# A change to a kernel

A Trainium2 kernel in raw Bass. Each change is traced through the code before it is run; then its result is given, and at the end why.

## The inputs

From the reference program:

~~~python
D_MODEL = 1024
BATCH = 1
SEQ = 1024
DEPTH = 1
CHUNK = 64
HEAD_DIM = 64
D_MIX = D_MODEL
ROPE_THETA = 10000.0
NORM_EPS = 1e-6
SUBLN_EPS = 1e-5
NEG_INF = -1e30
SWA_WIDTH = D_MIX // 2
SWA_HEADS = SWA_WIDTH // HEAD_DIM
SWA_KV_HEADS = 2
SWA_GROUP = SWA_HEADS // SWA_KV_HEADS
SWA_WINDOW = 128
SWA_WINDOW_CHUNKS = SWA_WINDOW // CHUNK
DIFF_WIDTH = D_MIX - SWA_WIDTH
DIFF_HEADS = DIFF_WIDTH // (2 * HEAD_DIM)
Q_BLOCK = 128
Q_A = SWA_HEADS * HEAD_DIM
K_A = SWA_KV_HEADS * HEAD_DIM
V_A = SWA_KV_HEADS * HEAD_DIM
G_A = SWA_WIDTH
Q_B = DIFF_HEADS * 2 * HEAD_DIM
K_B = DIFF_HEADS * 2 * HEAD_DIM
V_B = DIFF_HEADS * 2 * HEAD_DIM
G_B = DIFF_WIDTH
IN_COLS = [Q_A, K_A, V_A, G_A, Q_B, K_B, V_B, G_B]
SPLITS = [int(v) for v in np.cumsum(IN_COLS)[:-1]]
D_IN = int(sum(IN_COLS))
kernel_name = "hymba_swa_sink_diffattn_gated_trunk"
_drawn_inputs = setup_inputs
def setup_inputs(seed: int = 0) -> dict:
    key = jax.random.key(seed)
    ks = jax.random.split(key, 12)
    f32 = jnp.float32
    x = jax.random.normal(ks[0], (BATCH, SEQ, D_MODEL), f32)
    norm_w = 1.0 + 0.02 * jax.random.normal(ks[1], (DEPTH, D_MODEL), f32)
    w_in = jax.random.normal(ks[2], (DEPTH, D_MODEL, D_IN), f32) * D_MODEL ** -0.5
    sinks = 0.5 * jax.random.normal(ks[3], (DEPTH, SWA_HEADS), f32)
    lambda_q1 = 0.1 * jax.random.normal(ks[4], (DEPTH, HEAD_DIM), f32)
    lambda_k1 = 0.1 * jax.random.normal(ks[5], (DEPTH, HEAD_DIM), f32)
    lambda_q2 = 0.1 * jax.random.normal(ks[6], (DEPTH, HEAD_DIM), f32)
    lambda_k2 = 0.1 * jax.random.normal(ks[7], (DEPTH, HEAD_DIM), f32)
    subln_w = 1.0 + 0.02 * jax.random.normal(ks[8], (DEPTH, 2 * HEAD_DIM), f32)
    w_o = jax.random.normal(ks[9], (DEPTH, D_MIX, D_MODEL), f32) * D_MIX ** -0.5
    final_norm_w = 1.0 + 0.02 * jax.random.normal(ks[10], (D_MODEL,), f32)
    return {"x": x, "norm_w": norm_w, "w_in": w_in, "sinks": sinks,
            "lambda_q1": lambda_q1, "lambda_k1": lambda_k1,
            "lambda_q2": lambda_q2, "lambda_k2": lambda_k2,
            "subln_w": subln_w, "w_o": w_o, "final_norm_w": final_norm_w}
def setup_inputs(seed=0):
    import zlib
    import numpy as np
    out = dict(_drawn_inputs(seed))
    spreads = {}
    factors = {'norm_w': 3.843,
     'sinks': 64.0,
     'lambda_k1': 5.688,
     'lambda_q2': 6.038,
     'subln_w': 25.096,
     'final_norm_w': 8.493}
    for name, (base, spread) in spreads.items():
        noise = np.random.default_rng([zlib.crc32(name.encode()), seed]).standard_normal(out[name].shape)
        drawn = base * np.exp(spread * noise) if base else spread * noise
        out[name] = __import__('jax').numpy.asarray(drawn.astype(out[name].dtype))
    for name, factor in factors.items():
        out[name] = (out[name] * factor).astype(out[name].dtype)
    return out
~~~

## The kernel

This version passes the check below. Parts that the changes do not touch are left out, as marked.

~~~python
from contextlib import ExitStack
import numpy as np
import concourse.bass as bass
from concourse import mybir
F32 = mybir.dt.float32
F32R = mybir.dt.float32r
ALU = mybir.AluOpType
ACT = mybir.ActivationFunctionType
AX_X = mybir.AxisListType.X
P = 128
S = 1024
D = 1024
HD = 64
KD = D // P
NS = S // P
HALF = 512
NEG = -1e30
CHUNK = 64
NB = 4
SCALE = HD ** -0.5
LAMBDA_INIT = 0.8 - 0.6
NORM_EPS = 1e-6
SUBLN_EPS = 1e-5
QA, KA, VA, GA, QB, KB, VB, GB = 0, 512, 640, 768, 1280, 1792, 2304, 2816
def weight_tiles():
    tiles = [("kb", 0), ("qb", 0), ("vb", 0)]
    for h, beside in zip(range(1, NB), (("va", 0), ("gb", 0), ("gb", 1))):
        tiles += [("kb", h), ("vb", h), ("qb", h), beside]
    tiles += [("qa", t) for t in range(4)] + [("ka", 0), ("gb", 2), ("gb", 3)] + [("ga", t) for t in range(4)]
    return tiles
TILES = weight_tiles()
NT = len(TILES)
STACKED = ("qb", "kb")
PROLOGUE = 4
WA = NB * NS
COLUMNS = {"qa": QA, "ka": KA, "va": VA, "ga": GA, "qb": QB, "kb": KB, "vb": VB, "gb": GB}
def make_plan():
    plan, waiting, unstacked, loads = [], [], [], []
    def project(half, a=0, b=3 * KD):
        plan.append(("proj", half, a, b))
    def evacuate(half):
        for n in loads:
            plan.append(("load", n + 2))
        loads.clear()
        plan.append(("copy", half))
        if half[1] == 1 and half[0] + 2 < NT:
            plan.append(("split", half[0] + 2))
            loads.append(half[0] + 2)
        waiting.append(half)
    def place(keep=0):
        while len(waiting) > keep:
            half = waiting.pop(0)
            plan.append(("place", half))
            if TILES[half[0]][0] in STACKED:
                unstacked.append(half)
    def stack():
        plan.extend(("stack", half) for half in unstacked)
        unstacked.clear()
    def settle(keep=0):
        place(keep)
        stack()
    def attend(w, ahead):
        for v in ahead[:-1]:
            plan.extend(("scores", v, m) for m in range(2) if v < WA or m == v % 2)
            plan.append(("softmax", v))
        for v in ahead[-1:]:
            plan.extend(("scores", v, m) for m in range(2) if v < WA or m == v % 2)
            plan.extend([("softmax", v)] if v < WA else [("values", w), ("softmax", v)])
        if w is not None and (not ahead or ahead[-1] < WA):
            plan.append(("values", w))
# ... lines 71 to 87 left out
        if half == (2, 0):
            attend(None, [0])
    settle()
    fills = []
    for h in range(1, NB):
        n = 3 + 4 * (h - 1)
        fills += [[x] for x in ((n, 0), (n, 1), (n + 1, 0), (n + 1, 1), (n + 2, 0), (n + 3, 0), (n + 2, 1), (n + 3, 1))]
    n = 3 + 4 * (NB - 1)
    fills += [[(n + t, 0), (n + t, 1)] for t in range(4)]
    fills += [[(t, h)] for t in range(n + 4, NT) for h in range(2)]
    steps = WA + 2 * NS
    fills += [[] for _ in range(steps - len(fills))]
    windowed_gates = 0
    for w in range(steps):
        fill = fills[w]
        if fill:
            project(fill[0])
            evacuate(fill[0])
        plan += [("turns", w)]
        stack()
        attend(w, [v for v in ([w + 1] if w < WA - 1 else [w + 1, w + 2] if w == WA - 1 else [w + 2]) if v < steps])
        place()
        if len(fill) == 2:
            project(fill[1])
            evacuate(fill[1])
            stack()
            place()
        if not fill and w >= WA:
            done = sum(st[0] == "split" for st in plan)
            for n in range(done, min(done + 2, NT + KD)):
                plan += [("split", n), ("load", n + 2)]
            ready = (w - WA + 1) // 2
            plan += [("gate", i) for i in range(windowed_gates, min(windowed_gates + 2, ready))]
            windowed_gates = min(windowed_gates + 2, ready)
    plan += [("gate", i) for i in range(windowed_gates, NS)]
    done = sum(st[0] == "split" for st in plan)
    for n in range(done, NT + KD):
        plan += [("split", n), ("load", n + 2)]
    plan += [("msplit", 0), ("msplit", 1)]
    for i in range(NS):
        plan += [("out", i), ("result", i)]
        plan += [("msplit", i + 2)] if i + 2 < NS else []
    return plan
PLAN = make_plan()
def build(nc, x, norm_w, w_in, sinks, lq1, lk1, lq2, lk2, subln_w, w_o, final_w, cos_t, sin_t, out):
    x_rows = x.rearrange("b (i p) d -> p (b i) d", p=P)
    out_rows = out.rearrange("b (i p) d -> p (b i) d", p=P)
    w_cols = w_in.rearrange("l (k p) c -> p (l k) c", p=P)
    with ExitStack() as ctx:
        def keep(name, shape, dt=F32):
            return ctx.enter_context(nc.sbuf_tensor(name, shape, dt))
        ident = keep("ident", [P, P])
        w_raw = keep("w_raw", [P, 2, KD, P])
# ... lines 141 to 162 left out
        with ExitStack() as early:
            def first(name, shape, dt=F32):
                return early.enter_context(nc.sbuf_tensor(name, shape, dt))
# ... lines 166 to 175 left out
            xT_hi = first("xT_hi", [P, KD, S], F32R)
            xT_lo = first("xT_lo", [P, KD, S], F32R)
        with ExitStack() as tail:
            def last_of(name, shape, dt=F32):
                return tail.enter_context(nc.sbuf_tensor(name, shape, dt))
            ka = last_of("ka", [P, 2, S])
            mixA = last_of("mixA", [P, 4, S])
            gA = last_of("gA", [P, 4, S])
            mix_hi = last_of("mix_hi", [P, 2, KD, P], F32R)
            mix_lo = last_of("mix_lo", [P, 2, KD, P], F32R)
            x_again = last_of("x_again", [P, 2, D])
            y = last_of("y", [P, 2, D])
            res = last_of("res", [P, 2, D])
            fin_w = last_of("fin_w", [P, D])
            unused = last_of("unused", [P, D])
            wo_hi = last_of("wo_hi", [P, KD, D], F32R)
            wo_lo = last_of("wo_lo", [P, KD, D], F32R)
        x_in = o_b[:].rearrange("p h i e -> p (h i e)").rearrange("p (b d) -> p b d", d=D)
        mixB = o_b[:].rearrange("p h i e -> p h (i e)")
        norm_row = at[:, 1, :]
        at_a = at[:].rearrange("p b (h k) -> p b h k", h=4)
        pr_a = pr[:].rearrange("p b (h k) -> p b h k", h=4)
        def psum(name, shape):
            return ctx.enter_context(nc.psum_tensor(name, shape, F32))
        pS = psum("pS", [P, 2, 1024])
        pT = psum("pT", [P, 2, HALF])
# ... lines 202 to 204 left out
        def sem(name):
            return ctx.enter_context(nc.semaphore(name))
# ... lines 207 to 215 left out
        x_norm = sem("x_norm")
        turn_ok = sem("turn_ok")
        turn_act = sem("turn_act")
        turn_dve = sem("turn_dve")
        xhi_ok = sem("xhi_ok")
        w_in_s = [sem(f"w_in{b}") for b in range(2)]
        w_hi_ok = sem("w_hi_ok")
        w_lo_ok = sem("w_lo_ok")
        proj_ok = sem("proj_ok")
        copy_ok = sem("copy_ok")
        gate_ok = sem("gate_ok")
        swap_s = [sem(f"swap{b}") for b in range(2)]
        rope_mul = sem("rope_mul")
# ... lines 229 to 233 left out
        scores_ok = [sem(f"scores_ok{m}") for m in range(2)]
        max_ok = [sem(f"max_ok{m}") for m in range(2)]
        exp_ok = [sem(f"exp_ok{m}") for m in range(2)]
        esink_ok = sem("esink_ok")
        at_ok = sem("at_ok")
        av_ok = sem("av_ok")
# ... lines 240 to 244 left out
        mhi_ok = sem("mhi_ok")
        mlo_ok = sem("mlo_ok")
        out_ok = sem("out_ok")
        y_ok = sem("y_ok")
# ... lines 249 to 253 left out
        stored = [sem(f"stored{b}") for b in range(2)]
        dve_chain = sem("dve_chain")
        pool_chain = sem("pool_chain")
        projs = [st[1] for st in PLAN if st[0] == "copy"]
        kind_of = [TILES[t][0] for t, _ in projs]
        number = {ph: n for n, ph in enumerate(projs)}
        n_attention = max(n for n, ph in enumerate(projs) if PLAN.index(("copy", ph)) < PLAN.index(("values", WA + 2 * NS - 1)))
        def count(n, kinds):
            return sum(k in kinds for k in kind_of[:n])
        ROTARY, VALUE, GATE = ("qa", "ka", "qb", "kb"), ("va", "vb"), ("ga", "gb")
        def bank_no(n):
            return n % 4 if n < PROLOGUE or n > n_attention else 4
        def bank(n):
            b = bank_no(n)
            return pP[:, :] if b == 4 else pS[:, b // 2, (b % 2) * HALF:(b % 2 + 1) * HALF]
        turns = []
        for st in PLAN:
            if st[0] == "xturn":
# ... lines 272 to 281 left out
        att_turns = [t for t in turns if t[0] == "a"]
        att_no = {t: n for n, t in enumerate(att_turns)}
        def turns_of(w):
            return [t for t in att_turns if t[1] == w]
        def turns_read(n, kinds):
            return sum(t[0] in kinds for t in turns[:n + 1])
        def wait_bank_free(pe, n):
            earlier = [j for j in range(n) if bank_no(j) == bank_no(n)]
            if earlier:
                pe.wait_ge(copy_ok, earlier[-1] + 1)
                if kind_of[earlier[-1]] in GATE:
                    pe.wait_ge(gate_ok, count(earlier[-1] + 1, GATE))
            if n > n_attention:
                pe.wait_ge(exp_ok[bank_no(n) // 2], WA + NS)
        def wait_stage_free(eng, n):
            if n < 2:
                return
            if kind_of[n - 2] == "gb":
                eng.wait_ge(turn_dve, turns_read(turn_no[("o", projs[n - 2])], ("x", "o")))
            elif kind_of[n - 2] == "ga":
                eng.wait_ge(gate_ok, count(n - 1, GATE))
            elif kind_of[n - 2] in VALUE:
                eng.wait_ge(turn_ok, turn_no[("v", projs[n - 2])] + 1)
            elif kind_of[n - 2] in STACKED:
                eng.wait_ge(stack_s[n % 2], stacked(n - 2))
            else:
                eng.wait_ge(rope_ok, count(n - 1, ROTARY))
        def swaps(n):
            return 64 * sum(kind_of[j] in ROTARY for j in range(n % 2, n + 1, 2))
        def stacked(n):
            return 16 * sum({"kb": 4, "qb": 8}.get(kind_of[j], 0) for j in range(n % 2, n + 1, 2))
        def tile_done(kind, j, half=1):
            return number[(TILES.index((kind, j)), half)] + 1
        def o_visit(w):
            return w // 4 if w < WA else NS + w - WA
        def visit(w):
            return w if w < WA else WA + (w - WA) // 2
        def o_stat(stat, v):
            return stat[:, 2 + v // 2, 4 * (v % 2):4 * (v % 2) + 4]
        def columns_a(i):
            return (P, P) if i == 0 else (CHUNK, P + CHUNK)
        block = ctx.enter_context(nc.Block())
        @block.sync
        def _(sp):
            def load_w(n):
                if n >= NT + KD:
                    return
                if n >= 2:
                    sp.wait_ge(w_hi_ok, n - 1)
                    sp.wait_ge(w_lo_ok, n - 1)
                b = n % 2
                if n >= NT:
                    e = n - NT
                    dst = w_raw[:, b].rearrange("p k c -> p (k c)")
                    for g in range(2):
                        r = g * 4 * HD + e * HD if e < 4 else e * P + g * HD
                        sp.dma_start(dst[g * HD:(g + 1) * HD], w_o[0, r:r + HD, :]).then_inc(w_in_s[b], 16)
                    return
                kind, j = TILES[n]
                for g in range(2):
                    if kind in ("qa", "ga"):
                        c = COLUMNS[kind] + g * 4 * HD + j * HD
                        sp.dma_start(w_raw[:, b, :, g * HD:(g + 1) * HD], w_cols[:, :, c:c + HD]).then_inc(w_in_s[b], 16)
                    else:
                        c = COLUMNS[kind] + j * P
                        k = slice(g * KD // 2, (g + 1) * KD // 2)
                        sp.dma_start(w_raw[:, b, k, :], w_cols[:, k, c:c + P]).then_inc(w_in_s[b], 16)
            sp.dma_start(x_in[:, 0, :], x_rows[:, 0, :]).then_inc(x_in_s[0], 16)
            sp.dma_start(norm_row, norm_w[0:1, :].broadcast_to([P, D])).then_inc(norm_in, 16)
            for b in range(1, 4):
                sp.dma_start(x_in[:, b, :], x_rows[:, b, :]).then_inc(x_in_s[b], 16)
            load_w(0)
            load_w(1)
            for dst, src in ((lam_in[:, 0], lq1[0:1, :].broadcast_to([P, HD])),
# ... lines 356 to 359 left out
                             (sink[:], sinks[0:1, :].broadcast_to([P, 8]))):
                sp.dma_start(dst, src).then_inc(const_in, 16)
            sp.dma_start(cos[:], cos_t).then_inc(table_in, 16)
            sp.dma_start(sin[:], sin_t).then_inc(table_in, 16)
# ... lines 364 to 416 left out
        def _(pe):
            def turn(t, blocks):
                n = turn_no[t]
                if n >= 2 and turns[n - 2][0] in ("x", "o"):
                    pe.wait_ge(turn_dve, turns_read(n - 2, ("x", "o")))
                elif n >= 2:
                    pe.wait_ge(turn_act, turns_read(n - 2, ("a", "v")))
                for k, src in enumerate(blocks):
                    tr = pe.transpose(pT[:, n % 2, k * P:(k + 1) * P], src, ident[:])
                tr.then_inc(turn_ok, 1)
            pe.wait_ge(const_ok, 1)
            for st in PLAN:
# ... lines 429 to 482 left out
                        pe.wait_ge(rope_ok, count(tile_done("ka", 0), ROTARY))
# ... lines 484 to 499 left out
                if st[0] == "values":
# ... lines 501 to 503 left out
                    for t in turns_of(w):
                        pe.wait_ge(turn_act, turns_read(turn_no[t], ("a", "v")))
                        src = aT[:, att_no[t] % 2, :]
                        if w < WA:
                            h, i = w // NS, w % NS
                            if i in (0, 4) and t[2] == 0:
                                v = ("v", (TILES.index(("vb", h)), i // 4))
                                pe.wait_ge(turn_act, turns_read(turn_no[v], ("a", "v")))
                            for k in range(4 * t[2], min(4 * t[2] + 4, i + 1)):
                                mm = pe.matmul(pO[:, (i % 4) * P:(i % 4 + 1) * P], src[:, (k % 4) * P:(k % 4 + 1) * P],
                                               vb[:, h % 2, k, :], start=(k == 0), stop=(k == i))
                        else:
                            i = (w - WA) // 2
                            if i == 0:
                                v = ("v", (TILES.index(("va", 0)), 1))
                                pe.wait_ge(turn_act, turns_read(turn_no[v], ("a", "v")))
                            k = i - len(turns_of(w)) + 1 + t[2]
                            mm = pe.matmul(pO[:, :], va[:, k, :], src, start=(t is turns_of(w)[0]),
                                           stop=(t is turns_of(w)[-1]))
                        mm.then_inc(av_ok, 1)
                if st[0] == "out":
                    i = st[1]
                    b = i % 2
                    if i == 0:
                        for m in range(2):
                            pe.wait_ge(exp_ok[m], WA + NS)
                        pe.wait_ge(w_hi_ok, NT + KD)
                        pe.wait_ge(w_lo_ok, NT + KD)
                    if i >= 2:
                        pe.wait_ge(y_ok, i - 1)
                    pe.wait_ge(mlo_ok, i + 1)
                    for c in range(2):
                        cols = slice(c * HALF, (c + 1) * HALF)
                        for q in range(3 * KD):
                            k, part = q // 3, q % 3
                            mm = pe.matmul(pS[:, b, cols], (mix_hi, mix_hi, mix_lo)[part][:, b, k, :],
                                           (wo_hi, wo_lo, wo_hi)[part][:, k, cols], start=(q == 0), stop=(q == 3 * KD - 1))
                    mm.then_inc(out_ok, 1)
        @block.scalar
        def _(act):
            def copy(out_, in_, scale=1.0):
                return nc.scalar.activation(out_, in_, ACT.Copy, scale=scale)
            for st in PLAN:
                if st[0] == "lambda":
                    act.wait_ge(lam_dot, 2)
                    nc.scalar.activation(lam_s[:, 2:4], lam_s[:, 0:2], ACT.Exp).then_inc(lam_exp, 1)
                if st[0] == "xsquare":
                    s = st[1]
                    act.wait_ge(x_in_s[s % 4], 16 * (s // 4 + 1))
                    if s:
                        act.wait_ge(x_ss, s)
                    nc.scalar.activation(pr[:, 0, :], x_in[:, s % 4, :], ACT.Square,
                                         accum_out=ss[:, 0, s:s + 1]).then_inc(x_ss, 1)
                if st[0] == "xturn":
                    s = st[1]
                    for r in range(2):
                        n = turn_no[("x", s, r)]
                        act.wait_ge(turn_ok, n + 1)
                        copy(xT_hi[:, 4 * r:4 * r + 4, s * P:(s + 1) * P],
                             pT[:, n % 2, :].rearrange("p (k s) -> p k s", k=4)).then_inc(xhi_ok, 1)
                if st[0] == "split":
                    n = st[1]
                    act.wait_ge(w_in_s[n % 2], 32 * (n // 2 + 1))
                    if n < NT:
                        if n >= 2:
                            act.wait_ge(proj_ok, number[(n - 2, 1)] + 1)
                        copy(w_hi[:, n % 2], w_raw[:, n % 2]).then_inc(w_hi_ok, 1)
                    else:
                        if n == NT:
                            act.wait_ge(proj_ok, len(projs))
                        copy(wo_hi[:, n - NT, :], w_raw[:, n % 2].rearrange("p k c -> p (k c)")).then_inc(w_hi_ok, 1)
                if st[0] == "copy":
                    n = number[st[1]]
                    act.wait_ge(proj_ok, n + 1)
                    wait_stage_free(act, n)
                    if kind_of[n] in GATE:
                        nc.scalar.activation(raw[:, n % 2, :], bank(n), ACT.Tanh, scale=0.5).then_inc(copy_ok, 1)
                    else:
                        copy(raw[:, n % 2, :], bank(n), SCALE if kind_of[n][0] == "q" else 1.0).then_inc(copy_ok, 1)
                if st[0] == "stack":
                    n = number[st[1]]
                    act.wait_ge(rope_ok, count(n + 1, ROTARY))
                    copy(swp[:, n % 2, :].bitcast(F32R), raw[:, n % 2, :]).then_inc(stack_hi, 1)
                if st[0] == "place" and TILES[st[1][0]][0] in VALUE:
                    n = turn_no[("v", st[1])]
                    (t, half), j = st[1], TILES[st[1][0]][1]
                    act.wait_ge(turn_ok, n + 1)
                    if TILES[t][0] == "vb":
                        if j >= 2:
                            act.wait_ge(av_ok, sum(x_[1] < NS * (j - 1) for x_ in att_turns))
                        dst = vb[:, j % 2, 4 * half:4 * half + 4, :]
                    else:
                        dst = va[:, 4 * half:4 * half + 4, :]
                    copy(dst, pT[:, n % 2, :].rearrange("p (k s) -> p k s", k=4)).then_inc(turn_act, 1)
                if st[0] == "softmax":
                    w = st[1]
# ... lines 600 to 617 left out
                if st[0] == "turns":
                    for t in turns_of(st[1]):
                        n, a = turn_no[t], att_no[t]
                        act.wait_ge(turn_ok, n + 1)
                        if a >= 2:
                            act.wait_ge(av_ok, a - 1)
                        width = P * min(4, st[1] % NS + 1 - 4 * t[2]) if st[1] < WA else HALF
                        copy(aT[:, a % 2, 0:width], pT[:, n % 2, 0:width]).then_inc(turn_act, 1)
                if st[0] == "values":
                    w = st[1]
                    if w >= WA or w % 4 == 3:
                        act.wait_ge(av_ok, att_no[turns_of(w)[-1]] + 1)
                    if w < WA and w % 4 == 3:
                        h, i = w // NS, w % NS
                        if w >= 7:
                            act.wait_ge(o_ss, w // 4)
                        nc.scalar.activation(o_sq[:], pO[:].rearrange("p (k e) -> p k e", k=4), ACT.Square)
                        copy(o_b[:, h, i - 3:i + 1, :], pO[:].rearrange("p (k e) -> p k e", k=4)).then_inc(o_copied, 1)
                    if w >= WA:
                        i, r = (w - WA) // 2, slice((w % 2) * HD, (w % 2 + 1) * HD)
                        copy(mixA[r, :, i * P:(i + 1) * P], pO[r, :].rearrange("p (k e) -> p k e", k=4)).then_inc(o_copied, 1)
                if st[0] == "msplit":
                    i = st[1]
                    if i == 0:
                        act.wait_ge(av_ok, len(att_turns))
                        act.wait_ge(turn_dve, turns_read(len(turns) - 1, ("x", "o")))
                    act.wait_ge(mixa_ok, i + 1)
                    if i >= 2:
                        act.wait_ge(out_ok, i - 1)
                    copy(mix_hi[:, i % 2, 0:4, :], mixA[:, :, i * P:(i + 1) * P])
                    copy(mix_hi[:, i % 2, 4:8, :], mixB[:, :, i * P:(i + 1) * P]).then_inc(mhi_ok, 1)
                if st[0] == "result":
                    i = st[1]
                    act.wait_ge(y_ok, i + 1)
                    if i >= 2:
                        act.wait_ge(stored[i % 2], 16 * (i // 2))
                    nc.scalar.activation(res[:, i % 2, :], y[:, i % 2, :], ACT.Square,
                                         accum_out=ss[:, 1, i:i + 1]).then_inc(y_ss, 1)
        @block.vector
        def _(dve):
            chain = [0]
            def link(ins):
                chain[0] += 1
                ins.then_inc(dve_chain, 1)
                dve.wait_ge(dve_chain, chain[0])
            for st in PLAN:
# ... lines 664 to 706 left out
                if st[0] == "place":
# ... lines 708 to 727 left out
                    if kind == "gb":
                        tn = turn_no[("o", st[1])]
                        dve.wait_ge(turn_ok, tn + 1)
                        dve.wait_ge(gate_ok, count(n + 1, GATE))
                        nc.vector.scalar_tensor_tensor(out=mixB[:, j, frames], in0=pT[:, tn % 2, :], scalar=sub_ws[:, 0:1],
                                                       in1=swp[:, n % 2, :], op0=ALU.mult,
                                                       op1=ALU.mult).then_inc(turn_dve, 1)
                if st[0] == "stack":
                    n = number[st[1]]
                    dve.wait_ge(stack_hi, count(n + 1, STACKED))
                    nc.vector.tensor_tensor(raw[:, n % 2, :].bitcast(F32R), raw[:, n % 2, :], swp[:, n % 2, :],
                                            ALU.subtract).then_inc(stack_lo, 1)
                if st[0] == "gate":
                    i = st[1]
                    dve.wait_ge(o_copied, NS + 2 * i + 2)
                    dve.wait_ge(gate_ok, count(len(projs), GATE))
                    rows = mixA[:, :, i * P:(i + 1) * P]
                    nc.vector.scalar_tensor_tensor(out=rows, in0=rows, scalar=0.5, in1=gA[:, :, i * P:(i + 1) * P],
                                                   op0=ALU.mult, op1=ALU.mult).then_inc(mixa_ok, 1)
                if st[0] == "softmax" and st[1] < WA:
                    w = st[1]
                    keys = (w % NS + 1) * P
                    for m in range(2):
                        dve.wait_ge(scores_ok[m], w + 1)
                        link(nc.vector.memset(pS[0:CHUNK, m, keys - CHUNK:keys], NEG))
                        nc.vector.tensor_reduce(nmax[:, m, 0:1], pS[:, m, 0:keys], AX_X, ALU.max,
                                                negate=True).then_inc(max_ok[m], 1)
                    for m in range(2):
                        dve.wait_ge(exp_ok[m], w + 1)
                    link(nc.vector.reciprocal(rinv[:, :, 0:1], rsum[:, :, 0:1]))
                    link(nc.vector.tensor_scalar(rinv[:, 1, 1:2], rinv[:, 1, 0:1], neg_lam[:, 0:1], None, ALU.mult))
# ... lines 759 to 761 left out
                    nc.vector.scalar_tensor_tensor(out=at[:, w % 2, 0:keys], in0=pr[:, 0, 0:keys], scalar=rinv[:, 0, 0:1],
                                                   in1=pr[:, 1, 0:keys], op0=ALU.mult, op1=ALU.add).then_inc(at_ok, 1)
                if st[0] == "softmax" and st[1] >= WA:
                    w = st[1]
# ... lines 766 to 773 left out
                    nc.vector.tensor_tensor(esink[:, 0, :], nmax[:, m, :], neg_sink[:, 4 * m:4 * m + 4],
                                            ALU.subtract).then_inc(max_ok[m], 1)
                    dve.wait_ge(exp_ok[m], visit(w) + 1)
                    dve.wait_ge(esink_ok, w - WA + 1)
                    link(nc.vector.tensor_tensor(rsum[:, m, :], rsum[:, m, :], esink[:, 1, :], ALU.add))
# ... lines 779 to 784 left out
                if st[0] == "values" and st[1] < WA and st[1] % 4 == 3:
                    v = o_visit(st[1])
                    dve.wait_ge(o_copied, v + 1)
                    nc.vector.tensor_reduce(o_stat(ss, v), o_sq[:], AX_X, ALU.add).then_inc(o_ss, 1)
                if st[0] == "values" and st[1] % 4 == 0 and 4 <= st[1] <= WA:
                    v = o_visit(st[1]) - 1 if st[1] < WA else NS - 1
                    dve.wait_ge(o_rstd, v + 1)
                    rows = o_b[:, v // 2, 4 * (v % 2):4 * (v % 2) + 4, :]
                    nc.vector.tensor_tensor(rows, rows, o_stat(rstd, v).unsqueeze(2).broadcast_to([P, 4, P]),
                                            ALU.mult).then_inc(o_norm, 1)
                if st[0] == "msplit":
                    i = st[1]
                    dve.wait_ge(mhi_ok, i + 1)
                    for g, mix in enumerate((mixA, mixB)):
                        lo = nc.vector.tensor_tensor(mix_lo[:, i % 2, 4 * g:4 * g + 4, :], mix[:, :, i * P:(i + 1) * P],
                                                     mix_hi[:, i % 2, 4 * g:4 * g + 4, :].bitcast(F32), ALU.subtract)
                    lo.then_inc(mlo_ok, 1)
                if st[0] == "result":
                    i = st[1]
                    b = i % 2
                    if i == 0:
                        dve.wait_ge(fin_in, 16)
                    dve.wait_ge(out_ok, i + 1)
                    dve.wait_ge(x_again_s[b], 16 * (i // 2 + 1))
                    nc.vector.tensor_tensor(y[:, b, :], pS[:, b, :], x_again[:, b, :], ALU.add).then_inc(y_ok, 1)
                    dve.wait_ge(y_rstd, i + 1)
                    nc.vector.scalar_tensor_tensor(out=res[:, b, :], in0=y[:, b, :], scalar=rstd[:, 1, i:i + 1],
                                                   in1=fin_w[:], op0=ALU.mult, op1=ALU.mult).then_inc(res_ok, 1)
        @block.gpsimd
        def _(pool):
            chain = [0]
            def link(ins):
                chain[0] += 1
                ins.then_inc(pool_chain, 1)
                pool.wait_ge(pool_chain, chain[0])
            def inverse_root(stat, sums, scale, eps, done):
                mean, root = stat
                link(nc.gpsimd.tensor_scalar(mean, sums, scale, eps, ALU.mult, ALU.add))
                nc.gpsimd.tensor_tensor(root, mean, minus_half[:, 0:root.shape[1]], ALU.pow).then_inc(done, 1)
            link(nc.gpsimd.memset(minus_half[:], -0.5))
            link(nc.gpsimd.memset(ident[:], 0.0))
            nc.gpsimd.affine_select(out=ident[:], in_=ident[:], compare_op=ALU.not_equal, fill=1.0, base=0,
                                    pattern=[[-1, P]], channel_multiplier=1).then_inc(const_ok, 1)
            for st in PLAN:
                if st[0] == "xnorm":
                    s = st[1]
                    pool.wait_ge(x_ss, s + 1)
                    inverse_root((ms[:, 0, s:s + 1], rstd[:, 0, s:s + 1]), ss[:, 0, s:s + 1], 1.0 / D, NORM_EPS, x_rstd)
                if st[0] == "split" and st[1] >= NT:
                    n = st[1]
                    pool.wait_ge(w_hi_ok, n + 1)
                    nc.gpsimd.tensor_tensor(wo_lo[:, n - NT, :], w_raw[:, n % 2].rearrange("p k c -> p (k c)"),
                                            wo_hi[:, n - NT, :].bitcast(F32), ALU.subtract).then_inc(w_lo_ok, 1)
                if st[0] == "copy" and TILES[st[1][0]][0] in ROTARY:
                    n = number[st[1]]
                    half = st[1][1]
                    frames = slice(half * HALF, (half + 1) * HALF)
                    if n == 0:
                        pool.wait_ge(table_in, 32)
                    pool.wait_ge(swap_s[n % 2], swaps(n))
                    nc.gpsimd.tensor_tensor(swp[:, n % 2, :], swp[:, n % 2, :], sin[:, frames],
                                            ALU.mult).then_inc(rope_mul, 1)
                if st == ("values", 3 * NS - 1):
                    for m in range(2):
                        pool.wait_ge(scores_ok[m], 3 * NS)
                    nc.gpsimd.memset(ka[:], 0.0).then_inc(ka_zero, 1)
                if st[0] == "values" and st[1] < WA and st[1] % 4 == 3:
                    v = o_visit(st[1])
                    pool.wait_ge(o_ss, v + 1)
                    inverse_root((o_stat(ms, v), o_stat(rstd, v)), o_stat(ss, v), 1.0 / P, SUBLN_EPS, o_rstd)
                if st[0] == "result":
                    i = st[1]
                    pool.wait_ge(y_ss, i + 1)
                    inverse_root((ms[:, 1, i:i + 1], rstd[:, 1, i:i + 1]), ss[:, 1, i:i + 1], 1.0 / D, NORM_EPS, y_rstd)
def rotary_tables():
    inv_freq = (1.0 / (np.float32(10000.0) ** (np.arange(0, HD, 2, dtype=np.float32) / np.float32(HD)))).astype(np.float32)
    freqs = np.arange(S, dtype=np.float32)[None, :] * inv_freq[:, None]
    c, s = np.cos(freqs.astype(np.float64)), np.sin(freqs.astype(np.float64))
    return (np.concatenate([c, c] * 2).astype(np.float32), np.concatenate([-s, s] * 2).astype(np.float32))
_INS = ["x", "norm_w", "w_in", "sinks", "lambda_q1", "lambda_k1", "lambda_q2", "lambda_k2", "subln_w", "w_o",
        "final_norm_w"]
def kernel(**inputs):
# ... lines 867 to 871 left out
    for name, a in [(n, inputs[n]) for n in _INS] + [("cos", cos_t), ("sin", sin_t)]:
        arrays[f"in_{name}"] = np.ascontiguousarray(a)
        args.append(nc.dram_tensor(f"in_{name}", arrays[f"in_{name}"].shape, F32, kind="ExternalInput").ap())
    args.append(nc.dram_tensor("out", (1, S, D), F32, kind="ExternalOutput").ap())
# ... lines 876 to 879 left out
~~~

## The check

Each version is built for the chip and then run in the instruction-level simulator with its race detector on. The run must end, and the outputs must be finite and agree with the reference within bounds. A version can fail by a data race, a semaphore race, a deadlock, NaN or inf, wrong values, a read of memory that it has not written, or a refusal by the build. The simulator fills memory that was never written with NaN and refuses most reads of bytes that still belong to an earlier tile.

## Change 1, to the kernel above

~~~diff
--- before.py
+++ after.py
@@ -24,9 +24,10 @@
 QA, KA, VA, GA, QB, KB, VB, GB = 0, 512, 640, 768, 1280, 1792, 2304, 2816
 def weight_tiles():
     tiles = [("kb", 0), ("qb", 0), ("vb", 0)]
-    for h, beside in zip(range(1, NB), (("va", 0), ("gb", 0), ("gb", 1))):
+    for h, beside in zip(range(1, NB), (("va", 0), ("qa", 0), ("qa", 1))):
         tiles += [("kb", h), ("vb", h), ("qb", h), beside]
-    tiles += [("qa", t) for t in range(4)] + [("ka", 0), ("gb", 2), ("gb", 3)] + [("ga", t) for t in range(4)]
+    tiles += [("qa", 2), ("qa", 3), ("ka", 0), ("gb", 0)] + [("ga", t) for t in range(4)]
+    tiles += [("gb", h) for h in range(1, NB)]
     return tiles
 TILES = weight_tiles()
 NT = len(TILES)
@@ -91,42 +92,34 @@
     fills = []
     for h in range(1, NB):
         n = 3 + 4 * (h - 1)
-        fills += [[x] for x in ((n, 0), (n, 1), (n + 1, 0), (n + 1, 1), (n + 2, 0), (n + 3, 0), (n + 2, 1), (n + 3, 1))]
-    n = 3 + 4 * (NB - 1)
-    fills += [[(n + t, 0), (n + t, 1)] for t in range(4)]
-    fills += [[(t, h)] for t in range(n + 4, NT) for h in range(2)]
+        fills += [(n, 0), (n, 1), (n + 1, 0), (n + 1, 1), (n + 2, 0), (n + 3, 0), (n + 2, 1), (n + 3, 1)]
+    fills += [(t, h) for t in range(3 + 4 * (NB - 1), NT) for h in range(2)]
     steps = WA + 2 * NS
-    fills += [[] for _ in range(steps - len(fills))]
     windowed_gates = 0
     for w in range(steps):
-        fill = fills[w]
-        if fill:
-            project(fill[0])
-            evacuate(fill[0])
+        if w < len(fills):
+            project(fills[w])
+            evacuate(fills[w])
         plan += [("turns", w)]
         stack()
         attend(w, [v for v in ([w + 1] if w < WA - 1 else [w + 1, w + 2] if w == WA - 1 else [w + 2]) if v < steps])
         place()
-        if len(fill) == 2:
-            project(fill[1])
-            evacuate(fill[1])
-            stack()
-            place()
-        if not fill and w >= WA:
-            done = sum(st[0] == "split" for st in plan)
-            for n in range(done, min(done + 2, NT + KD)):
-                plan += [("split", n), ("load", n + 2)]
-            ready = (w - WA + 1) // 2
-            plan += [("gate", i) for i in range(windowed_gates, min(windowed_gates + 2, ready))]
-            windowed_gates = min(windowed_gates + 2, ready)
+        if w == len(fills) - 1:
+            plan += [("load", n) for n in range(NT + 2, NT + KD)]
+            plan += [("split", NT), ("split", NT + 1)]
+        if w >= len(fills) - 6:
+            ready = min((w - WA + 1) // 2, windowed_gates + 2)
+            plan += [("gate", i) for i in range(windowed_gates, ready)]
+            windowed_gates = ready
+    plan += [("msplit", 0), ("msplit", 1)]
+    plan += [("split", NT + 2), ("split", NT + 3)]
     plan += [("gate", i) for i in range(windowed_gates, NS)]
-    done = sum(st[0] == "split" for st in plan)
-    for n in range(done, NT + KD):
-        plan += [("split", n), ("load", n + 2)]
-    plan += [("msplit", 0), ("msplit", 1)]
-    for i in range(NS):
-        plan += [("out", i), ("result", i)]
-        plan += [("msplit", i + 2)] if i + 2 < NS else []
+    plan += [("msplit", 2)]
+    plan += [("split", NT + e) for e in range(4, KD)]
+    plan += [("out", 0, 2), ("result", 0), ("msplit", 3), ("result", 1), ("msplit", 4)]
+    for i in range(2, NS):
+        plan += [("out", i, 1), ("result", i)]
+        plan += [("msplit", i + 3)] if i + 3 < NS else []
     return plan
 PLAN = make_plan()
 def build(nc, x, norm_w, w_in, sinks, lq1, lk1, lq2, lk2, subln_w, w_o, final_w, cos_t, sin_t, out):
@@ -179,17 +172,20 @@
             def last_of(name, shape, dt=F32):
                 return tail.enter_context(nc.sbuf_tensor(name, shape, dt))
             ka = last_of("ka", [P, 2, S])
+            _mix_place = last_of("mix_place", [P, 2, 2, KD, P])
+            gA = last_of("gA", [P, 4, S])
             mixA = last_of("mixA", [P, 4, S])
-            gA = last_of("gA", [P, 4, S])
-            mix_hi = last_of("mix_hi", [P, 2, KD, P], F32R)
-            mix_lo = last_of("mix_lo", [P, 2, KD, P], F32R)
             x_again = last_of("x_again", [P, 2, D])
             y = last_of("y", [P, 2, D])
             res = last_of("res", [P, 2, D])
             fin_w = last_of("fin_w", [P, D])
-            unused = last_of("unused", [P, D])
+            _sin_place = last_of("sin_place", [P, D])
             wo_hi = last_of("wo_hi", [P, KD, D], F32R)
+            with nc.sbuf_tensor("wo_in", [P, KD, D], F32) as wo_in:
+                pass
             wo_lo = last_of("wo_lo", [P, KD, D], F32R)
+        with ExitStack() as last:
+            mix_parts = last.enter_context(nc.sbuf_tensor("mix_parts", [P, 3, 2, KD, P], F32R))
         x_in = o_b[:].rearrange("p h i e -> p (h i e)").rearrange("p (b d) -> p b d", d=D)
         mixB = o_b[:].rearrange("p h i e -> p h (i e)")
         norm_row = at[:, 1, :]
@@ -219,6 +215,7 @@
         turn_dve = sem("turn_dve")
         xhi_ok = sem("xhi_ok")
         w_in_s = [sem(f"w_in{b}") for b in range(2)]
+        wo_in_s = [sem(f"wo_in{e}") for e in range(KD)]
         w_hi_ok = sem("w_hi_ok")
         w_lo_ok = sem("w_lo_ok")
         proj_ok = sem("proj_ok")
@@ -257,12 +254,11 @@
         projs = [st[1] for st in PLAN if st[0] == "copy"]
         kind_of = [TILES[t][0] for t, _ in projs]
         number = {ph: n for n, ph in enumerate(projs)}
-        n_attention = max(n for n, ph in enumerate(projs) if PLAN.index(("copy", ph)) < PLAN.index(("values", WA + 2 * NS - 1)))
         def count(n, kinds):
             return sum(k in kinds for k in kind_of[:n])
         ROTARY, VALUE, GATE = ("qa", "ka", "qb", "kb"), ("va", "vb"), ("ga", "gb")
         def bank_no(n):
-            return n % 4 if n < PROLOGUE or n > n_attention else 4
+            return n % 4 if n < PROLOGUE else 4
         def bank(n):
             b = bank_no(n)
             return pP[:, :] if b == 4 else pS[:, b // 2, (b % 2) * HALF:(b % 2 + 1) * HALF]
@@ -291,8 +287,6 @@
                 pe.wait_ge(copy_ok, earlier[-1] + 1)
                 if kind_of[earlier[-1]] in GATE:
                     pe.wait_ge(gate_ok, count(earlier[-1] + 1, GATE))
-            if n > n_attention:
-                pe.wait_ge(exp_ok[bank_no(n) // 2], WA + NS)
         def wait_stage_free(eng, n):
             if n < 2:
                 return
@@ -318,24 +312,30 @@
             return w if w < WA else WA + (w - WA) // 2
         def o_stat(stat, v):
             return stat[:, 2 + v // 2, 4 * (v % 2):4 * (v % 2) + 4]
+        def wo_raw(e):
+            return w_raw[:, (NT + e) % 2].rearrange("p k c -> p (k c)") if e < 2 else wo_in[:, e, :]
+        def mix_part(i):
+            return (i + 1) % 3
+        def out_banks(i):
+            return pT[:].rearrange("p b c -> p (b c)") if i % 3 == 2 else pS[:, i % 3, :]
         def columns_a(i):
             return (P, P) if i == 0 else (CHUNK, P + CHUNK)
         block = ctx.enter_context(nc.Block())
         @block.sync
         def _(sp):
             def load_w(n):
-                if n >= NT + KD:
-                    return
-                if n >= 2:
+                if n == NT + 2:
+                    sp.wait_ge(proj_ok, len(projs))
+                if 2 <= n < NT + 2:
                     sp.wait_ge(w_hi_ok, n - 1)
                     sp.wait_ge(w_lo_ok, n - 1)
                 b = n % 2
                 if n >= NT:
                     e = n - NT
-                    dst = w_raw[:, b].rearrange("p k c -> p (k c)")
+                    dst = wo_raw(e)
                     for g in range(2):
                         r = g * 4 * HD + e * HD if e < 4 else e * P + g * HD
-                        sp.dma_start(dst[g * HD:(g + 1) * HD], w_o[0, r:r + HD, :]).then_inc(w_in_s[b], 16)
+                        sp.dma_start(dst[g * HD:(g + 1) * HD], w_o[0, r:r + HD, :]).then_inc(wo_in_s[e], 16)
                     return
                 kind, j = TILES[n]
                 for g in range(2):
@@ -522,23 +522,30 @@
                                            stop=(t is turns_of(w)[-1]))
                         mm.then_inc(av_ok, 1)
                 if st[0] == "out":
-                    i = st[1]
-                    b = i % 2
-                    if i == 0:
-                        for m in range(2):
-                            pe.wait_ge(exp_ok[m], WA + NS)
-                        pe.wait_ge(w_hi_ok, NT + KD)
-                        pe.wait_ge(w_lo_ok, NT + KD)
-                    if i >= 2:
-                        pe.wait_ge(y_ok, i - 1)
-                    pe.wait_ge(mlo_ok, i + 1)
-                    for c in range(2):
-                        cols = slice(c * HALF, (c + 1) * HALF)
-                        for q in range(3 * KD):
-                            k, part = q // 3, q % 3
-                            mm = pe.matmul(pS[:, b, cols], (mix_hi, mix_hi, mix_lo)[part][:, b, k, :],
-                                           (wo_hi, wo_lo, wo_hi)[part][:, k, cols], start=(q == 0), stop=(q == 3 * KD - 1))
-                    mm.then_inc(out_ok, 1)
+                    blocks = range(st[1], st[1] + st[2])
+                    for i in blocks:
+                        if i < 2:
+                            pe.wait_ge(exp_ok[i], WA + NS)
+                        elif i == 2:
+                            pe.wait_ge(turn_act, turns_read(len(turns) - 1, ("a", "v")))
+                            pe.wait_ge(turn_dve, turns_read(len(turns) - 1, ("x", "o")))
+                        else:
+                            pe.wait_ge(y_ok, i - 2)
+                        pe.wait_ge(mlo_ok, i + 1)
+                    for k in range(KD):
+                        if st[1] == 0:
+                            pe.wait_ge(w_hi_ok, NT + k + 1)
+                            pe.wait_ge(w_lo_ok, NT + k + 1)
+                        for i in blocks:
+                            mix_hi, mix_lo = mix_parts[:, mix_part(i), 0, k, :], mix_parts[:, mix_part(i), 1, k, :]
+                            for c in range(2):
+                                cols = slice(c * HALF, (c + 1) * HALF)
+                                for mix, wo in ((mix_hi, wo_hi), (mix_hi, wo_lo), (mix_lo, wo_hi)):
+                                    mm = pe.matmul(out_banks(i)[:, cols], mix, wo[:, k, cols],
+                                                   start=(k == 0 and mix is mix_hi and wo is wo_hi),
+                                                   stop=(k == KD - 1 and mix is mix_lo))
+                            if k == KD - 1:
+                                mm.then_inc(out_ok, 1)
         @block.scalar
         def _(act):
             def copy(out_, in_, scale=1.0):
@@ -563,15 +570,16 @@
                              pT[:, n % 2, :].rearrange("p (k s) -> p k s", k=4)).then_inc(xhi_ok, 1)
                 if st[0] == "split":
                     n = st[1]
-                    act.wait_ge(w_in_s[n % 2], 32 * (n // 2 + 1))
                     if n < NT:
+                        act.wait_ge(w_in_s[n % 2], 32 * (n // 2 + 1))
                         if n >= 2:
                             act.wait_ge(proj_ok, number[(n - 2, 1)] + 1)
                         copy(w_hi[:, n % 2], w_raw[:, n % 2]).then_inc(w_hi_ok, 1)
                     else:
+                        act.wait_ge(wo_in_s[n - NT], 32)
                         if n == NT:
                             act.wait_ge(proj_ok, len(projs))
-                        copy(wo_hi[:, n - NT, :], w_raw[:, n % 2].rearrange("p k c -> p (k c)")).then_inc(w_hi_ok, 1)
+                        copy(wo_hi[:, n - NT, :], wo_raw(n - NT)).then_inc(w_hi_ok, 1)
                 if st[0] == "copy":
                     n = number[st[1]]
                     act.wait_ge(proj_ok, n + 1)
@@ -638,14 +646,16 @@
                         copy(mixA[r, :, i * P:(i + 1) * P], pO[r, :].rearrange("p (k e) -> p k e", k=4)).then_inc(o_copied, 1)
                 if st[0] == "msplit":
                     i = st[1]
+                    if i == 2:
+                        for m in range(2):
+                            act.wait_ge(scores_ok[m], WA + NS)
                     if i == 0:
-                        act.wait_ge(av_ok, len(att_turns))
                         act.wait_ge(turn_dve, turns_read(len(turns) - 1, ("x", "o")))
                     act.wait_ge(mixa_ok, i + 1)
-                    if i >= 2:
-                        act.wait_ge(out_ok, i - 1)
-                    copy(mix_hi[:, i % 2, 0:4, :], mixA[:, :, i * P:(i + 1) * P])
-                    copy(mix_hi[:, i % 2, 4:8, :], mixB[:, :, i * P:(i + 1) * P]).then_inc(mhi_ok, 1)
+                    if i >= 3:
+                        act.wait_ge(out_ok, i - 2)
+                    copy(mix_parts[:, mix_part(i), 0, 0:4, :], mixA[:, :, i * P:(i + 1) * P])
+                    copy(mix_parts[:, mix_part(i), 0, 4:8, :], mixB[:, :, i * P:(i + 1) * P]).then_inc(mhi_ok, 1)
                 if st[0] == "result":
                     i = st[1]
                     act.wait_ge(y_ok, i + 1)
@@ -740,7 +750,7 @@
                 if st[0] == "gate":
                     i = st[1]
                     dve.wait_ge(o_copied, NS + 2 * i + 2)
-                    dve.wait_ge(gate_ok, count(len(projs), GATE))
+                    dve.wait_ge(gate_ok, count(tile_done("ga", 3), GATE))
                     rows = mixA[:, :, i * P:(i + 1) * P]
                     nc.vector.scalar_tensor_tensor(out=rows, in0=rows, scalar=0.5, in1=gA[:, :, i * P:(i + 1) * P],
                                                    op0=ALU.mult, op1=ALU.mult).then_inc(mixa_ok, 1)
@@ -796,8 +806,8 @@
                     i = st[1]
                     dve.wait_ge(mhi_ok, i + 1)
                     for g, mix in enumerate((mixA, mixB)):
-                        lo = nc.vector.tensor_tensor(mix_lo[:, i % 2, 4 * g:4 * g + 4, :], mix[:, :, i * P:(i + 1) * P],
-                                                     mix_hi[:, i % 2, 4 * g:4 * g + 4, :].bitcast(F32), ALU.subtract)
+                        hi, lo_ = (mix_parts[:, mix_part(i), part, 4 * g:4 * g + 4, :] for part in range(2))
+                        lo = nc.vector.tensor_tensor(lo_, mix[:, :, i * P:(i + 1) * P], hi.bitcast(F32), ALU.subtract)
                     lo.then_inc(mlo_ok, 1)
                 if st[0] == "result":
                     i = st[1]
@@ -806,7 +816,7 @@
                         dve.wait_ge(fin_in, 16)
                     dve.wait_ge(out_ok, i + 1)
                     dve.wait_ge(x_again_s[b], 16 * (i // 2 + 1))
-                    nc.vector.tensor_tensor(y[:, b, :], pS[:, b, :], x_again[:, b, :], ALU.add).then_inc(y_ok, 1)
+                    nc.vector.tensor_tensor(y[:, b, :], out_banks(i), x_again[:, b, :], ALU.add).then_inc(y_ok, 1)
                     dve.wait_ge(y_rstd, i + 1)
                     nc.vector.scalar_tensor_tensor(out=res[:, b, :], in0=y[:, b, :], scalar=rstd[:, 1, i:i + 1],
                                                    in1=fin_w[:], op0=ALU.mult, op1=ALU.mult).then_inc(res_ok, 1)
@@ -833,7 +843,7 @@
                 if st[0] == "split" and st[1] >= NT:
                     n = st[1]
                     pool.wait_ge(w_hi_ok, n + 1)
-                    nc.gpsimd.tensor_tensor(wo_lo[:, n - NT, :], w_raw[:, n % 2].rearrange("p k c -> p (k c)"),
+                    nc.gpsimd.tensor_tensor(wo_lo[:, n - NT, :], wo_raw(n - NT),
                                             wo_hi[:, n - NT, :].bitcast(F32), ALU.subtract).then_inc(w_lo_ok, 1)
                 if st[0] == "copy" and TILES[st[1][0]][0] in ROTARY:
                     n = number[st[1]]
~~~

### Trace

1. Hunks in order.
- `weight_tiles`: `qa` 0,1 move beside heads 2,3; `gb` 1..3 go last.
- `make_plan`: one half per visit; new places for `load`, `split`, `gate`, `msplit`, `out`.
- Tail layout: `mix_place`, `gA`, `mixA` reordered; `wo_in` opened and closed before `wo_lo`; `mix_parts` on a new stack.
- Semaphores: eight `wo_in_s`.
- Banks: `n_attention` and its `exp_ok` wait removed; late projections use `pP`.
- Helpers `wo_raw`, `mix_part`, `out_banks`; `load_w` waits.
- PE `out`: k outer, up to two blocks, third accumulator in `pT`.
- ScalarE `split`, `msplit`; VectorE `gate`, `msplit`, `result`; GpSimd `split` source.

2. Tile order. Indices: 0-2 head 0; 3-6 kb1, vb1, qb1, va; 7-10 kb2, vb2, qb2, qa0; 11-14 kb3, vb3, qb3, qa1; 15,16 qa2, qa3; 17 ka; 18 gb0; 19-22 ga; 23-25 gb1..3. `NT`=26, as before. `fills` has 24 + 22 = 46 entries against 48 steps, so `w < len(fills)` guards 46 and 47. Does every windowed operand precede its use? `ka` is filled at w=28,29; scores of visit 32 are issued at w=31. The printed wait `count(tile_done("ka", 0), ROTARY)` covers all `qa` halves, since all four are before `ka`. Closed. `va` is unmoved.

3. Is `ka` moved in time? It was at fills 28,29 as tile 19, and is there as tile 17. Its zeroing is tied to `("values", 23)`. No change. `qa` 0, however, is placed at w=13..15, formerly w=24. Its destination is in left-out lines; no tail tensor named in the diff holds `qa`. That cannot be decided further.

4. Interleaved stages at w=12..15: qb half 0, qa half 0, qb half 1, qa half 1. Can stage n%2 be overwritten before its stack? qb half 0 stacks at w+1, after the other parity's evacuation, and the next same-parity copy is at w+2. `wait_stage_free` then waits `stack_s[n % 2]` at `stacked(n - 2)`; for a `qa` predecessor it waits `rope_ok` at `count(n - 1, ROTARY)`, which includes n-2. Safe and without a cycle.

5. Weight loads. After (23,1) comes `("split", 25)`, with `load(27)` emitted at (24,0). So loads 26 and 27 are issued by `evacuate`. `range(NT + 2, NT + KD)` covers 28..33 at w=45. All eight output blocks load once. `wo_in_s[e]` gets two increments of 16; ScalarE waits 32, with one semaphore per block, so no other DMA can meet the wait. Blocks 0,1 land in `w_raw` after `w_hi_ok` and `w_lo_ok` reach n-1.

6. Do blocks 2..7 land on live bytes? SP waits `proj_ok` at `len(projs)` at load 28, before all six. The final projection is already issued at w=45, so SP does not block its own producer. `wo_in` is freed before `wo_lo` is allocated, both 32 KiB, so `wo_in[:, e]` and `wo_lo[:, e]` coincide. ScalarE reads block e into `wo_hi` and increments `w_hi_ok`; GpSimd waits `w_hi_ok` at n+1 and subtracts elementwise in place. Splits of e=0,1 write only their own rows. PE waits `w_lo_ok` at NT+k+1 before reading. No other block's rows are touched.

7. Tail bytes. Old prefix: 8+16+16+8+8+8+8+8+4+4 = 88 KiB. New: 8+16+16+16+8+8+8+4+4 = 88 KiB. So `x_again` onward and `wo_hi` keep their addresses; `gA` stays at 24 KiB; `mixA` moves from 8 to 40 KiB, the old mix bytes. `mix_parts` is 3·2·8·128·4 = 24576 B, exactly `ka` + `mix_place`.

8. Is `mixA` at 40-56 KiB safe when first written at w=32? Formerly those bytes were first written after all attention. Their early owner is in left-out lines 166-175. An operand dead after head 3 is covered by `av_ok` through visit 32; `w_hi` or another operand still live in windowed work could be a race. Undecided; it is the largest risk.

9. `mix_parts` slots. Block 0 uses part 1 (8-16 KiB), block 1 part 2 (16-24), block 2 part 0 (0-8, over `ka`). Before block 2 ScalarE waits `scores_ok[m]` at WA+NS for both m, so PE has finished with `ka`. Before block 0 it waits `turn_dve` for the final `("o", ...)` turn, issued on PE after the last projection; that is later than every differential matmul. The removed `av_ok` wait protected nothing printed here. Slot reuse: block 3 uses part 1 and waits `out_ok` at 1, block 4 part 2 waits 2, block 7 part 2 waits 5, the readers of block 4 included. VectorE's low part follows `mhi_ok`.

10. Gates. w=40: `min(4, 2)`=2, gates 0,1. w=41: gates 2,3. w=42: gate 4; w=43: gate 5; w=45: gate 6; w=47: gate 7. Gate 7 waits `o_copied` at 24, produced by `("values", 47)`, already in the plan. Gate 6 needs values 45, also present. The new wait `tile_done("ga", 3)` is met by w=39; all of `ga` is done, and `gb` does not write `gA`. At the end, `msplit` 0 and 1 need gates 0 and 1 only; ScalarE cannot stall.

11. `gb` writes `mixB` in place. Could the last head be unnormalised? Head 3's final rows are normalised at w=32; `gb` 3 runs at w=44,45. `msplit` waits all of `turn_dve`. Ordered.

12. PSUM. Late projections use `pP`, guarded by `copy_ok` and `gate_ok` of the previous one. Output blocks 0,1 use `pS[:, 0]` and `pS[:, 1]` after `exp_ok[i]` at 40. Block 2 uses `pT` after both turn counters. Block 3 waits `y_ok` 1, block 5 waits 3 (block 2 read), block 7 waits 5 (block 4 read). The Trainium skill's PSUM page says `first_mm` clears a whole 2 KiB bank; here each 512-column half has its own bank, so the four interleaved groups never share one. `start` occurs only at k=0 on the hi·hi product, `stop` at k=7 on the lo product.

13. `out_ok`: with two blocks, block 0's last matmul at k=7 increments, then block 1's. The plan has one `("out", 0, 2)` and six single ones: eight increments. Result i waits i+1. Result 0 precedes `msplit` 3, which waits only 1; `out` 2 needs `mlo_ok` 3, produced before `out` 0. No cycle.

14. Left-out SP lines load `x_again` and `fin_w`. If a trigger hangs on `gate`, it moves to w=40 while projections run; the waits there are not visible.

15. Weighing: no printed line yields a stale read, missing increment or overlapping accumulation. The candidates left are unseen owners: the 40 KiB region under `mixA`, and the earlier `qa` destination; either could show as a race. The riskiest printed access, the in-place `wo_lo` over `wo_in`, is closed by `pool.wait_ge(w_hi_ok, n + 1)`. The forecast is a pass, with a data race as the alternative.

Verdict before the run: it passes the check (chance of passing: 70 in 100).

### Result

The version passed the check.

## Why change 1 passed

A near version failed with a semaphore race:

~~~text
SemaphoreRace: Activation (I-4388) waits for semaphore $117 w_in0 >= 448, which can be met by SP (I-437) (incremented it to 432), SP (I-438) (incremented it to 448) and also by SP (I-448) (incremented it to 496), SP (I-449) (incremented it to 512): on hardware the wait may pass after either.
~~~

From that version to this one:

~~~diff
--- before.py
+++ after.py
@@ -216,4 +216,5 @@
         xhi_ok = sem("xhi_ok")
         w_in_s = [sem(f"w_in{b}") for b in range(2)]
+        wo_in_s = [sem(f"wo_in{e}") for e in range(KD)]
         w_hi_ok = sem("w_hi_ok")
         w_lo_ok = sem("w_lo_ok")
@@ -335,5 +336,5 @@
                     for g in range(2):
                         r = g * 4 * HD + e * HD if e < 4 else e * P + g * HD
-                        sp.dma_start(dst[g * HD:(g + 1) * HD], w_o[0, r:r + HD, :]).then_inc(w_in_s[b], 16)
+                        sp.dma_start(dst[g * HD:(g + 1) * HD], w_o[0, r:r + HD, :]).then_inc(wo_in_s[e], 16)
                     return
                 kind, j = TILES[n]
@@ -570,10 +571,11 @@
                 if st[0] == "split":
                     n = st[1]
-                    act.wait_ge(w_in_s[n % 2], 32 * (n // 2 + 1))
                     if n < NT:
+                        act.wait_ge(w_in_s[n % 2], 32 * (n // 2 + 1))
                         if n >= 2:
                             act.wait_ge(proj_ok, number[(n - 2, 1)] + 1)
                         copy(w_hi[:, n % 2], w_raw[:, n % 2]).then_inc(w_hi_ok, 1)
                     else:
+                        act.wait_ge(wo_in_s[n - NT], 32)
                         if n == NT:
                             act.wait_ge(proj_ok, len(projs))
~~~

The easiest place to break was completion counting for the eight output weight blocks. `if 2 <= n < NT + 2` drops the `w_hi_ok` and `w_lo_ok` waits from loads 28 to 33. At load 28 SP waits only `proj_ok`, which says nothing about load 26's DMAs.

The near version let these loads increment `w_in_s[b]`. Load 26 brings `w_in0` to 448, which is 32 * (26 // 2 + 1), the value ScalarE waits for. The message names 432 and 448, the two halves of load 26, and also 496 and 512, likely load 30. All can be in flight together, so the count may reach 448 while a half of load 26 is missing.

The passing version uses `.then_inc(wo_in_s[e], 16)` and `act.wait_ge(wo_in_s[n - NT], 32)`. Each semaphore gets exactly two increments of 16, so 32 means both halves landed. In the kernel before the change, shared counts were safe because load n waited for `w_hi_ok` at n-1, which split n-2 produces only after its own DMA wait.

The deciding rule is in the message, and the Trainium skill's page "DMA: Bandwidth & Descriptors" agrees: two DMAs in flight on one semaphore can fill each other's count. Neither version was run on a chip (not run).

The trace in hindsight. Step 5 decided the point shown by the near version: "one semaphore per block, so no other DMA can meet the wait". It did not say that shared counts had become unsafe once loads 28 to 33 lost their split waits; step 15 ranked the in-place `wo_lo` over `wo_in` as the riskiest printed access instead, and step 6 closed that correctly. Steps 3, 8 and 14 rested on left-out lines: where `qa` lives, who owned the 40 to 56 KiB bytes under `mixA`, and the unseen SP waits. The pass settles these three for the simulator only.

To carry over. When a change lets DMA loads run ahead by dropping the wait on their consumer, check whether several loads in flight still share one counting semaphore while a wait on it asks for less than the total of them all; if so, give each such load its own, or keep the wait that separates them.
